# A change to a kernel

A Trainium2 kernel in Tile. Each change is traced through the code before it is run; then its result is given, and at the end why.

## The inputs

From the reference program:

~~~python
D_MODEL = 2048
BATCH = 1
SEQ = 256
DEPTH = 1
PLE_DIM = 256
N_HEADS = 16
HEAD_DIM = 128
D_ATTN = N_HEADS * HEAD_DIM
D_RNN = ((4 * D_MODEL // 3 + 255) // 256) * 256
N_RNN_BLOCKS = 16
RNN_BLOCK = D_RNN // N_RNN_BLOCKS
CONV_WIDTH = 4
LRU_C = 8.0
D_FF = ((8 * D_MODEL + 3 * 256 - 1) // (3 * 256)) * 256
Q_BLOCK = 128
EPS = 1e-6
IN_WIDTHS = (D_RNN, D_RNN, D_ATTN, D_ATTN, D_ATTN, D_MODEL, D_MODEL)
D_IN = sum(IN_WIDTHS)
IN_SPLIT_POINTS = tuple(int(v) for v in np.cumsum(IN_WIDTHS)[:-1])
kernel_name = "hybrid_rglru_stickbreaking_block"
_drawn_inputs = setup_inputs
def setup_inputs(seed: int = 0) -> dict:
    key = jax.random.key(seed)
    ks = jax.random.split(key, 24)
    f32 = jnp.float32
    def nrm(k, shape, fan_in):
        return jax.random.normal(k, shape, f32) * (fan_in ** -0.5)
    def gain(k, shape):
        return 1.0 + 0.02 * jax.random.normal(k, shape, f32)
    u = jax.random.uniform(ks[9], (DEPTH, D_RNN), f32, 0.9, 0.999)
    s = u ** (1.0 / LRU_C)
    lru_lambda = jnp.log(s) - jnp.log1p(-s)
    return {
        "x": jax.random.normal(ks[0], (BATCH, SEQ, D_MODEL), f32),
        "p": jax.random.normal(ks[1], (DEPTH, BATCH, SEQ, PLE_DIM), f32),
        "g_mix": gain(ks[2], (DEPTH, D_MODEL)),
        "w_in": nrm(ks[3], (DEPTH, D_MODEL, D_IN), D_MODEL),
        "conv_w": nrm(ks[4], (DEPTH, CONV_WIDTH, D_RNN), CONV_WIDTH),
        "conv_b": 0.02 * jax.random.normal(ks[5], (DEPTH, D_RNN), f32),
        "w_rg_a": nrm(ks[6], (DEPTH, N_RNN_BLOCKS, RNN_BLOCK, RNN_BLOCK), RNN_BLOCK),
        "b_rg_a": 0.02 * jax.random.normal(ks[7], (DEPTH, D_RNN), f32),
        "w_rg_x": nrm(ks[8], (DEPTH, N_RNN_BLOCKS, RNN_BLOCK, RNN_BLOCK), RNN_BLOCK),
        "b_rg_x": 0.02 * jax.random.normal(ks[10], (DEPTH, D_RNN), f32),
        "lru_lambda": lru_lambda,
        "q_gain": gain(ks[11], (DEPTH, HEAD_DIM)),
        "k_gain": gain(ks[12], (DEPTH, HEAD_DIM)),
        "w_rnn_out": nrm(ks[13], (DEPTH, D_RNN, D_MODEL), D_RNN),
        "w_attn_out": nrm(ks[14], (DEPTH, D_ATTN, D_MODEL), D_ATTN),
        "w_o": nrm(ks[15], (DEPTH, D_MODEL, D_MODEL), D_MODEL),
        "g_ffn": gain(ks[16], (DEPTH, D_MODEL)),
        "w_ffn_gu": nrm(ks[17], (DEPTH, D_MODEL, 2 * D_FF), D_MODEL),
        "w_ffn_down": nrm(ks[18], (DEPTH, D_FF, D_MODEL), D_FF),
        "g_ple": gain(ks[19], (DEPTH, D_MODEL)),
        "w_ple_gate": nrm(ks[20], (DEPTH, D_MODEL, D_MODEL), D_MODEL),
        "w_ple_proj": nrm(ks[21], (DEPTH, PLE_DIM, D_MODEL), PLE_DIM),
    }
def setup_inputs(seed=0):
    import zlib
    import numpy as np
    out = dict(_drawn_inputs(seed))
    spreads = {}
    factors = {'g_mix': 5.507,
     'b_rg_a': 8.0,
     'b_rg_x': 8.0,
     'q_gain': 8.0,
     'k_gain': 8.0,
     'g_ffn': 4.468,
     'g_ple': 64.0,
     'conv_b': 2.697}
    for name, (base, spread) in spreads.items():
        noise = np.random.default_rng([zlib.crc32(name.encode()), seed]).standard_normal(out[name].shape)
        drawn = base * np.exp(spread * noise) if base else spread * noise
        out[name] = __import__('jax').numpy.asarray(drawn.astype(out[name].dtype))
    for name, factor in factors.items():
        out[name] = (out[name] * factor).astype(out[name].dtype)
    return out
~~~

## The kernel

This version passes the check below. Parts that the changes do not touch are left out, as marked.

~~~python
import math
from contextlib import ExitStack, contextmanager, nullcontext
import concourse.bass as bass
import concourse.tile as tile
from concourse import mybir
from concourse._compat import with_exitstack
F32 = mybir.dt.float32
F32R = mybir.dt.float32r
AF = mybir.ActivationFunctionType
ALU = mybir.AluOpType
P = 128
S = 256
D = 2048
DR = 2816
DA = 2048
DFF = 5632
PLE = 256
NB = 16
RB = DR // NB
HD = 128
EPS = 1e-6
KD = D // P
KR = DR // P
NPR = KR // 2
NPD = KD // 2
NHP = 8
FQ = [16, 16, 12]
FQ0 = [0, 16, 32]
NG = 11
A1, A2, A3, A4 = [("S", i, 2) for i in (1, 2, 3, 4)]
B1, B2, B3, B4 = [("S", i, 3) for i in (1, 2, 3, 4)]
FIRST3 = ["11", A1, 6, "T1", A2, 7, "T2", "21", "22", A3, "T3", 8, A4, 9, "T4", 10, 11, 12, 13, 14, 15]
EVEN3 = ["11", A1, 6, "T1", A2, 7, "21", 8, "T2", 9, "22", A3, 10, "T3", 11, A4, 12, "T4", 13, 14, 15]
EVEN4 = ["11", A1, 8, B1, "T1", 9, A2, B2, 10, "21", "T2", 11, "22", A3, 12, B3, "T3", 13, A4, B4, 14, "T4", 15]
LONG = ["11", 8, A1, 9, B1, "T1", 10, A2, 11, B2, "T2", 12, "21", 13, "22", A3, 14, B3, "T3", 15, A4, 16, B4, 17, "T4",
        18, 19, 20, 21]
TWELVE = [("S", 1, 0), ("S", 1, 1), 4, ("S", 2, 0), 5, ("S", 2, 1), 6, ("S", 3, 0), 7, ("S", 3, 1), 8, ("S", 4, 0), 9,
          ("S", 4, 1), 10, 11]
TWO = (0, 1)
FOUR = ("gu", "v", "ro", "qk")
LAST_GROUP = ("pg", 1)
W_BUFS = 4
RAW_AHEAD = 12.0
SUMS_AHEAD = 2
JOINS_AT = (0.0, 1.3, 2.7, 4.0)
TURNED_AT = {"first": (5, 7, 9, 11), "twelve": (4, 6, 8, 10), "even": (9, 11, 13, 15)}
NEG = -1e30
def pairs_of(name):
    if name[:2] == "dn":
        q = int(name[2])
        return [FQ0[q] // 2 + i for i in range(3 if FQ[q] == 16 else 2)]
    return (0, 1, 2, 3) if name in FOUR else (0, 1, 2)
def is_sum(x):
    return isinstance(x, str) or isinstance(x, tuple) and x[0] == "S"
def products(x, two=TWO):
    if isinstance(x, int):
        return [("2", (x, 0), None, 0), ("4", (x, 1), None, 0), ("3", (x, 0), None, 1), ("8", (x, 1), None, 1)]
    bank = {"11": "B", "T1": "5", "T2": "B", "T3": "B", "21": "2", "22": "3", "T4": "4"}
    if isinstance(x, str):
        return [(bank[x], x, p, c) for c, p in enumerate(two)]
    k = {1: ("11", "21"), 2: ("T1", "T2"), 3: ("22", "T3"), 4: ("T4",)}[x[1]]
    return [(bank[y], y, x[2], c) for c, y in enumerate(k)]
C_XR, C_GR, C_Q, C_K, C_V, C_GTR, C_GTA = 0, 22, 44, 60, 76, 92, 108
PC_CW, PC_CB, PC_BA, PC_BX, PC_LAM = 0, 88, 110, 132, 154
PC_GM, PC_GF, PC_GP, PC_QG, PC_KG = 176, 192, 208, 224, 225
NPC = 226
ATT_AT = (2, 7, 11)
ATT_FROM = (-1, 6, 14, 21, 29, 36, 43, 51)
TURN_AT = (None, None, 10, 12, 26, 30, 42, 49)
def rg_k_tiles(j):
    b0 = (P * j) // RB
    b1 = (P * j + P - 1) // RB
    k0 = (RB * b0) // P
    k1 = (RB * (b1 + 1) - 1) // P
    return list(range(k0, k1 + 1))
GATE_R_AT = {9: 2, 10: 3}
def plan():
    out = []
    def dense(w, m, ks, tag=0, nt=2):
        out.append(((w, m, tag), [(w, k, m + e) for k in ks for e in range(nt)]))
    def proj(c0, p):
        dense("in", c0 + 2 * p, range(KD))
    def gates(p):
        t = []
        for w in ("rga", "rgx"):
            for e in range(2):
                t += [(w, k, 2 * p + e) for k in rg_k_tiles(2 * p + e)]
        if len(t) <= 16:
            out.append((("rg", p), t))
        else:
            h = len(t) // 2
            out.append((("rg", p), t[:h]))
            out.append((("rg2", p), t[h:]))
    def block(c0, b):
        out.append((("blk", c0, b), [("in", k, c0 + 4 * b + e) for k in range(KD) for e in range(4)]))
    def tokens(name, g, w, cols, slots):
        for x in slots:
            if isinstance(x, int):
                t = [(w, x, m) for c in cols for m in c]
            elif x[0] == "x":
                t = [("pp", k, m) for k in range(2) for m in cols[x[1]]]
            elif isinstance(x, tuple):
                p = 2 * x[2]
                t = {1: [(p, 0), (p + 1, 0)], 2: [(p + 1, 1), (p, 1)]}.get(x[1], [])
                t = [(w, k, m) for k, c in t for m in cols[c]]
            elif x in ("T2", "T3", "T4"):
                t = []
            else:
                r, c = {"11": (0, 0), "21": (1, 0), "22": (1, 1), "T1": (0, 1)}[x]
                t = [(w, 2 * p + r, m) for p in pairs_of(name)[:2] for m in cols[c]]
            out.append((("tok", name, g, x), t))
    for stage, g, w, c0, c1, slots in HEAD:
        tokens(stage, g, w, [list(range(c, c + 4)) for c in (c0, c1)], slots)
    proj(C_XR, 0)
    proj(C_XR, 1)
    for p in range(NPR):
        proj(C_GR, p)
        if p + 2 < NPR:
            proj(C_XR, p + 2)
        gates(p)
        if p in GATE_R_AT:
            block(C_GTR, GATE_R_AT[p])
    for stage, g, w, c0, c1, slots in TAIL:
        if w is None:
            block(c0, g)
            continue
        tokens(stage, g, w, [list(range(c, c + 4)) for c in (c0, c1)], slots)
    return out
def tail():
    def wide(name, w, slots, c=0):
        return [(name, g, w, c + 8 * g, c + 8 * g + 4, slots[g]) for g in range(2)]
    def blocks(*cs):
        return [("blk", b, None, c, None, None) for c, b in cs]
    def gu(*gs):
        return [("gu", g, "gu", 4 * g, 44 + 4 * g, EVEN4 if g else FIRST3) for g in gs]
    def dn(q):
        k, p = FQ0[q], FQ0[q] // 2
        slots = [x + k if isinstance(x, int) else (*x[:2], x[2] + p) if isinstance(x, tuple) else x
                 for x in (EVEN3 if FQ[q] == 16 else TWELVE)]
        return wide(f"dn{q}", "dn", [slots] * 2)
    x = [("x", 0), ("x", 1)]
    return (wide("ro", "ro", [LONG] * 2) + wide("v", "in", [EVEN4] * 2, C_V)
            + [("qk", b, "in", C_Q + 4 * b, C_K + 4 * b, EVEN4) for b in range(2)]
            + blocks(*[(c, b) for b in (2, 3) for c in (C_Q, C_K)], *[(C_GTA, b) for b in range(4)])
            + wide("ao", "ao", [EVEN3] * 2) + wide("wo", "wo", [FIRST3, EVEN3]) + gu(0, 1, 2, 3) + dn(0) + gu(4, 5, 6, 7) + dn(1)
            + gu(8, 9, 10) + dn(2)
            + wide("pg", "pg", [FIRST3[:-4] + x + FIRST3[-4:]] * 2))
HEAD = [("gtr", 0, "in", C_GTR, C_GTR + 4, list(range(KD)))]
TAIL = tail()
PLAN = plan()
def cuts_of(i, nt):
    if i < 2:
        return [0, 4, 8]
    n = max(1, -(-nt // 8))
    return [round(nt * j / n) for j in range(n + 1)]
CHUNKS = []
OFFS = []
LAST = []
WTOT = 0
for _i, (_k, _t) in enumerate(PLAN):
    _c = cuts_of(_i, len(_t))
    for _a, _b in zip(_c[:-1], _c[1:]):
        CHUNKS.append((_i, _a, _b))
        OFFS.append(WTOT)
        WTOT += P * P * (_b - _a)
    LAST.append(len(CHUNKS))
CHUNK_OF = {PLAN[c[0]][0][1:]: j for j, c in enumerate(CHUNKS) if PLAN[c[0]][0][0] == "tok"}
def dma_order():
    t, took = [0.0], []
    for i, a, b in CHUNKS:
        k = PLAN[i][0]
        t.append(t[-1] + (0.68 * len(products(k[3])) if k[0] == "tok" and is_sum(k[3]) else 0.34 * (b - a)))
    plain, begin = [], {}
    for j, (i, _, _) in enumerate(CHUNKS):
        k = PLAN[i][0]
        if k[0] == "tok" and is_sum(k[3]):
            first = min(j, CHUNK_OF[(*k[1:3], "T2")]) if k[3] == "22" else j
            begin[j] = t[max(0, first - 6)] - RAW_AHEAD
        else:
            begin[j] = t[max(0, plain[-W_BUFS] - 4)] if len(plain) >= W_BUFS else 0.0
            plain.append(j)
    order = sorted(range(len(CHUNKS)), key=lambda j: begin[j])
    at = {j: n for n, j in enumerate(order)}
    upto, m = [0], 0
    for j in range(len(CHUNKS)):
        m = max(m, at[j] + 1)
        upto.append(m)
    return order, upto
DMA_ORDER, DMA_UPTO = dma_order()
HALVES = (1, 3)
SPLIT_BY_HALVES = (4,)
class Stream:
    def __init__(self, tc, w, p32, phl, quad, ahead_dma, ahead_split):
        self.tc, self.nc, self.w, self.quad = tc, tc.nc, w, quad
        self.p32, self.phl = p32, phl
        self.ad, self.asp = ahead_dma, ahead_split
        self.n_dma = self.n_sum = self.n_split = self.pos = 0
        self.last = None
        self.raw, self.sums, self.of, self.parts, self.after = {}, {}, {}, {}, {}
    def dma_to(self, n):
        n = DMA_UPTO[min(n, len(CHUNKS))]
        while self.n_dma < n:
            j = DMA_ORDER[self.n_dma]
            i, a, b = CHUNKS[j]
            c = P * (b - a)
            mode = PLAN[i][0][3] if PLAN[i][0][0] == "tok" else 0
            if is_sum(mode):
                if c:
                    t = self.quad()
                    self.raw[PLAN[i][0][1:]] = t
            else:
                if j in HALVES:
                    t = self.raw[j - 1][1][:, 512:]
                    self.raw[j] = t, None
                else:
                    t = self.p32.tile([P, 1024], F32, tag="w32", name=f"w32_{j}")
                    self.raw[j] = t, t
            if c:
                src = self.w[OFFS[j]:OFFS[j] + P * c].rearrange("(p c) -> p c", p=P)
                with self.tc.issue_after(self.last.ins) if self.last else nullcontext():
                    d = self.last = self.nc.sync.dma_start(t[:, :c], src)
            self.n_dma += 1
            if j in self.after:
                with self.tc.issue_after(d.ins):
                    self.after.pop(j)()
    def summed(self, key):
        *at, mode = key
        r = self.raw
        add = lambda o, a, b: self.nc.vector.tensor_tensor(o, a, b, ALU.add)
        g = lambda m: (*at, m)
        if isinstance(mode, tuple):
            _, i, p = mode
            if i == 2:
                y = r[g(("Y", p))] = self.quad()
                a, b = r.pop(g(("S", 1, p))), r[key]
                add(y[:, :512], a[:, :512], b[:, 512:])
                add(y[:, 512:], y[:, :512], b[:, :512])
                self.joins(b, 512, g(("S", 2, p)), 0)
                return y, 1024
            if i == 3:
                return r.pop(g(("S", 2, p))), 1024
            if i == 4:
                return r.pop(g(("Y", p)))[:, 512:], 512
            return r[key], 1024
        if mode in ("21", "22"):
            return r.pop(key), 1024
        if mode == "11":
            return r[key], 1024
        if mode == "T1":
            t, o = r[g("R")], r[g("12")] = r.pop(g("11")), r.pop(key)
            add(t, t, o)
            self.joins(o, 0, g("22"), 0)
            return t, 1024
        if mode == "T3":
            return r.pop(g("12")), 1024
        if mode == "T4":
            return r.pop(g("R")), 1024
        t = r[g("R")]
        self.dma_to(CHUNK_OF[g("22")] + 1)
        add(t, t, r[g("22")])
        return t, 1024
    def joins(self, t, c, key, a):
        j = CHUNK_OF[key]
        src = self.w[OFFS[j]:OFFS[j] + P * 1024].rearrange("(p c) -> p c", p=P)
        self.nc.gpsimd.dma_start(t[:, c:], src[:, a:a + 1024 - c], accum_op=ALU.add)
    def sum_to(self, n):
        n = min(n, len(CHUNKS))
        self.dma_to(n)
        while self.n_sum < n:
            j = self.n_sum
            k = PLAN[CHUNKS[j][0]][0]
            if k[0] == "tok" and is_sum(k[3]):
                m = k[3]
                b = {"T1": "11", "T2": "T1", "T4": "T2"}.get(m) if isinstance(m, str) else (
                    ("S", 2, m[2]) if m[1] == 4 else None)
                if b is not None and self.of[b] >= self.n_split:
                    return
                self.of[m] = j
                self.sums[j] = self.summed(k[1:])
            self.n_sum += 1
    def split_to(self, n):
        n = min(n, len(CHUNKS))
        while self.n_split < n:
            self.sum_to(self.n_split + 1)
            j = self.n_split
            i, a, b = CHUNKS[j]
            mode = PLAN[i][0][3] if PLAN[i][0][0] == "tok" else 0
            if is_sum(mode):
                t, c = self.sums.pop(j)
            else:
                t, c = self.raw.pop(j)[0], P * (b - a)
            o = 512 * (j in HALVES)
            if not o:
                hi = self.hi = self.phl.tile([P, 1024], F32R, tag="whi", name=f"whi_{j}")
                lo = self.lo = self.phl.tile([P, 1024], F32R, tag="wlo", name=f"wlo_{j}")
            else:
                hi, lo = self.hi, self.lo
            h, l = hi[:, o:o + c], lo[:, o:o + c]
            w = 512 if j in SPLIT_BY_HALVES else c
            for e in range(0, c, w):
                q = slice(e, e + w)
                self.hi_ins = self.nc.scalar.activation(h[:, q], t[:, q], AF.Copy)
                self.lo_ins = self.nc.vector.tensor_tensor(l[:, q], t[:, q], h[:, q].bitcast(F32), ALU.subtract)
            res = self.parts.setdefault(i, [])
            for x in range(c // P):
                s = slice(o + x * P, o + (x + 1) * P)
                res.append((hi[:, s], lo[:, s], hi, lo, o + x * P))
            self.n_split += 1
            g = lambda m: (*PLAN[i][0][1:3], m)
            if mode == "T2":
                self.joins(self.raw[g("R")], 0, g("21"), 0)
            elif isinstance(mode, tuple) and mode[:2] == ("S", 2):
                self.joins(self.raw[g(("Y", mode[2]))], 512, g(("S", 1, mode[2])), 512)
    def need(self, j):
        self.split_to(j + 1)
        self.dma_to(j + 1 + self.asp + self.ad)
        self.split_to(j + 1 + self.asp)
        self.sum_to(j + 1 + self.asp + SUMS_AHEAD)
    def take(self, key):
        i = self.pos
        assert PLAN[i][0] == key, (PLAN[i][0], key)
        self.pos += 1
        return Block(self, i)
class Block:
    def __init__(self, stream, i):
        self.st, self.first, self.n = stream, LAST[i - 1] if i else 0, len(PLAN[i][1])
        self.cuts = [max(CHUNKS[j][2], 1) for j in range(self.first, LAST[i])]
        self.i = i
        self.done = 0
    def columns(self, c):
        return self[4 * c] if len(self.cuts) > 1 else self.st.parts[self.i][4 * c] if self.done else (
            self[0], self.st.parts[self.i][4 * c])[1]
    def chunk(self, c):
        a = self.cuts[c - 1] if c else 0
        return [(x, self[x]) for x in range(a, self.cuts[c])]
    def __getitem__(self, n):
        while self.done == 0 or self.cuts[self.done - 1] <= n:
            self.st.need(self.first + self.done)
            self.done += 1
        return self.st.parts[self.i][n]
@with_exitstack
def tile_hybrid_block(ctx: ExitStack, tc: tile.TileContext, xT: bass.AP, x: bass.AP, pT: bass.AP,
                      prm: bass.AP, w: bass.AP, out: bass.AP):
    nc = tc.nc
    cst = ctx.enter_context(tc.tile_pool(name="cst", bufs=1))
    p32 = ctx.enter_context(tc.tile_pool(name="p32", bufs=W_BUFS))
    phl = ctx.enter_context(tc.tile_pool(name="phl", bufs=5))
    act = ctx.enter_context(tc.tile_pool(name="act", bufs=1))
    stat = ctx.enter_context(tc.tile_pool(name="stat", bufs=2))
    pps = ctx.enter_context(tc.tile_pool(name="pps", bufs=8, space=bass.MemoryType.PSUM))
    NT = {"Q": (31, 1024), "H": (18, 512)}
    cnt = [0]
    def tl(tag, dt=F32):
        cnt[0] += 1
        tag = "H" if tag in "CT" else "Q"
        n, c = NT[tag]
        return act.tile([P, c], dt, tag=tag, name=f"{tag}_{cnt[0]}", bufs=n)
    def psum():
        cnt[0] += 1
        return pps.tile([P, 512], F32, tag="ps", name=f"ps_{cnt[0]}")
    def f32(ap):
        return ap.bitcast(F32)
    def tt(o, a, b, op):
        nc.vector.tensor_tensor(o, a, b, op)
    def stt(o, a, s, b, op0, op1):
        nc.vector.scalar_tensor_tensor(o, a, s, b, op0, op1)
    def actv(o, i, f, **kw):
        nc.scalar.activation(o, i, f, **kw)
    S_ = Stream(tc, w, p32, phl, lambda: tl("X"), 4, 4)
    def load_x(t, i):
        nc.sync.dma_start(t, xT[:, 2 * i:2 * i + 2, :].rearrange("p k s -> p (k s)"))
    gm_sb = cst.tile([P, KD], F32, tag="gm", name="gm_sb")
    nc.scalar.dma_start(gm_sb, prm[:, PC_GM:PC_GM + KD])
    nc.scalar.preload_act_table_set("natural_log_exp_and_others")
    prm_sb = cst.tile([P, NPC], F32, tag="prm", name="prm_sb")
    xt = []
    def next_x():
        t = tl("C")
        load_x(t, len(xt))
        xt.append(t)
    t0 = tl("C")
    xt.append(t0)
    nc.sync.dma_start(t0[:, :256], xT[:, 0, :])
    S_.dma_to(1)
    S_.after = {2 * i + 1: next_x for i in range(1, NPD)}
    S_.dma_to(2)
    nc.sync.dma_start(t0[:, 256:], xT[:, 1, :])
    S_.after[12] = lambda: nc.sync.dma_start(prm_sb, prm)
    S_.dma_to(5)
    def pc(base, j):
        return prm_sb[:, base + j:base + j + 1]
    blank = tl("T", F32R)
    m = nc.vector.memset(blank.bitcast(F32), 0.0)
    warm = psum()
    for i in range(8):
        nc.tensor.matmul(warm, blank[:, :P], blank, start=True, stop=True)
    ones_r = cst.tile([P, P], F32R, tag="onesr", name="ones_r")
    ones = f32(ones_r)
    with tc.issue_after(m.ins):
        nc.vector.memset(ones, 1.0)
    eps_t = cst.tile([P, 1], F32, tag="eps", name="eps_t")
    nc.vector.memset(eps_t, EPS)
    one_t = cst.tile([P, 1], F32, tag="one", name="one_t")
    nc.vector.memset(one_t, 1.0)
    zero_t = cst.tile([P, 1], F32, tag="zero", name="zero_t")
    nc.vector.memset(zero_t, 0.0)
    tmp = tl("T")
    later_r = cst.tile([P, P], F32R, tag="laterr", name="later_r")
    nc.gpsimd.affine_select(tmp[:, :P], ones, [[-1, P]], ALU.is_gt, 0.0, base=0, channel_multiplier=1)
    nc.vector.tensor_copy(later_r, tmp[:, :P])
    zt = tl("T")
    nc.vector.memset(zt[:, :256], 0.0)
    negt = cst.tile([P, 256], F32, tag="neg", name="negt")
    neg = negt.rearrange("p (h q) -> p h q", h=2)
    nc.gpsimd.affine_select(neg, zt[:, :256].rearrange("p (h q) -> p h q", h=2),
                            [[0, 2], [1, P]], ALU.is_gt, NEG, base=0, channel_multiplier=-1)
    ident = cst.tile([P, P], F32, tag="ident", name="ident")
    nc.gpsimd.affine_select(ident, ones, [[-1, P]], ALU.is_equal, 0.0, base=0, channel_multiplier=1)
    def rsqrt_mean(o, ps, n):
        actv(o, ps, AF.Ln, scale=1.0 / n, bias=eps_t)
        actv(o, o, AF.Exp, scale=-0.5)
    rstd = cst.tile([P, 256], F32, tag="rstd", name="rstd")
    def parts(t):
        v = t.rearrange("p (e x s) -> p e x s", e=2, x=2)
        return v[:, :, 0, :], v[:, :, 1, :]
    def pair(t):
        return t.rearrange("p (e s) -> p e s", e=2)
    def split(src, tag):
        t = tl(tag, F32R)
        hi, lo = parts(t)
        actv(hi, pair(src), AF.Copy)
        tt(lo, pair(src), f32(hi), ALU.subtract)
        return t
    def rhs(pairs, k):
        o = (k % 2) * 512
        return pairs[k // 2][:, o:o + 512]
    def mm(ps, wt, x, first, last):
        wide = lambda: nc.tensor.matmul(ps, wt[0], x, start=first, stop=last)
        low = lambda: nc.tensor.matmul(ps[:, :256], wt[1], x[:, :256], start=False, stop=False)
        if first:
            wide()
            low()
        else:
            low()
            wide()
    def mm3(o, wt, xh, xl, start, stop):
        nc.tensor.matmul(o, wt[0], xh, start=start, stop=False)
        nc.tensor.matmul(o, wt[0], xl, start=False, stop=False)
        nc.tensor.matmul(o, wt[1], xh, start=False, stop=stop)
    def evac(o, ps):
        actv(o, ps[:, 256:], AF.Copy)
        tt(o, ps[:, :256], o, ALU.add)
    def dense(key, xs, nt=2, mid=None, pre=None):
        pss = [psum() for _ in range(nt)]
        b = S_.take(key)
        n = b.n // nt
        nc_ = len(b.cuts)
        def wide(x, wt):
            k, e = divmod(x, nt)
            nc.tensor.matmul(pss[e], wt[0], rhs(xs, k), start=(k == 0), stop=(k == n - 1))
        def low(x, wt):
            k, e = divmod(x, nt)
            nc.tensor.matmul(pss[e][:, :256], wt[1], rhs(xs, k)[:, :256], start=False, stop=False)
        for c in range(nc_):
            if pre is not None:
                pre()
            if c == nc_ // 2 and mid is not None:
                mid()
            tiles = b.chunk(c)
            for f in ((low, wide) if c % 2 or c == nc_ - 1 else (wide, low)):
                for x, wt in tiles:
                    f(x, wt)
        return pss
    def dense_sum(key, xs, tag, mid=None, post=None):
        t = tl(tag)
        pss = dense(key, xs, 2, mid)
        if post is not None:
            post()
        for e in range(2):
            evac(t[:, e * 256:e * 256 + 256], pss[e])
        return t
    def in_keys(c0, p):
        return ("in", c0 + 2 * p, 0)
    def norm_parts(x1, acc, first, gain, tag, sq=True):
        t = tl(tag, F32R)
        hi, lo = parts(t)
        for e in range(2):
            s = slice(e * 256, e * 256 + 256)
            g = gain[:, e:e + 1]
            actv(hi[:, e, :], x1[:, s], AF.Identity, scale=g)
            stt(lo[:, e, :], x1[:, s], g, f32(hi[:, e, :]), ALU.mult, ALU.subtract)
        if sq:
            norm_sq(x1, acc, first)
        return t
    def norm_sq(x1, acc, first):
        if first:
            actv(acc, x1, AF.Square)
        else:
            q = tl("T")
            actv(q, x1, AF.Square)
            tt(acc, acc, q, ALU.add)
    def norm_end(acc, r):
        pn = psum()
        for e in range(2):
            nc.tensor.matmul(pn[:, :256], ones, acc[:, e * 256:e * 256 + 256], start=(e == 0),
                             stop=(e == 1))
        rsqrt_mean(r, pn[:, :256], D)
    def scaled(t, r):
        for e in range(2):
            s = slice(e * 256, e * 256 + 256)
            tt(t[:, s], t[:, s], r, ALU.mult)
    pend, todo, deferred = [], [], []
    def later_on(at, f, first=True, tied=True):
        todo.append((at, f, first, tied))
    def run_todo(t):
        due = [x for x in todo if x[0] <= t]
        todo[:] = [x for x in todo if x[0] > t]
        for _, f, _, tied in due:
            with behind_splits() if tied else nullcontext():
                f()
    def tok(pairs, k, t):
        x = rhs(pairs, k)
        return x[:, t * P:t * P + P], x[:, 256 + t * P:384 + t * P]
    def prod(ps, x, wh, wl, start=False, stop=False, goes_on=False):
        nc.tensor.matmul(ps, x[0], wh, start=start, stop=False, skip_group_check=goes_on)
        nc.tensor.matmul(ps, x[0], wl, start=False, stop=False, skip_group_check=goes_on)
        return nc.tensor.matmul(ps, x[1], wh, start=False, stop=stop, skip_group_check=goes_on)
    def half_sums(h, defer=False):
        a11, a21, a12, a22 = (h[:, c * P:c * P + P] for c in range(4))
        q = tl("T")
        s1, s2, s3, s4 = (q[:, c * P:c * P + P] for c in range(4))
        tt(s1, a21, a22, ALU.subtract)
        tt(s2, s1, a11, ALU.subtract)
        tt(s3, a11, a21, ALU.subtract)
        tt(s4, a12, s2, ALU.add)
        t = tl("X", F32R)
        def in_parts():
            actv(t[:, :512], q, AF.Copy)
            tt(t[:, 512:], q, f32(t[:, :512]), ALU.subtract)
        if defer:
            deferred.append(in_parts)
        else:
            in_parts()
        return [(t[:, c * P:c * P + P], t[:, 512 + c * P:640 + c * P]) for c in range(4)]
    cA = cst.tile([P, KR], F32, tag="cA", name="cA")
    cT = cst.tile([P, KR], F32, tag="cT", name="cT")
    def decay_scales():
        lam = prm_sb[:, PC_LAM:PC_LAM + KR]
        sc = [cst.tile([P, KR], F32, tag=f"sc{i}", name=f"sc{i}") for i in range(4)]
# ... lines 550 to 558 left out
        stt(sc[2], sc[2], 1.0, sc[0], ALU.add, ALU.mult)
        nc.vector.tensor_scalar(sc[3], lam, -1.0, 0.0, ALU.mult, ALU.max)
        stt(sc[3], sc[2], 2.0, sc[3], ALU.mult, ALU.add)
        nc.vector.tensor_scalar(cA, sc[3], -8.0, None, ALU.mult)
# ... lines 563 to 565 left out
    def next_xg():
        i = len(xg)
        if i < NPD:
            xg.append(norm_parts(xt[i], None, False, gm_sb[:, 2 * i:2 * i + 2], "A", False))
    for i in range(2):
        with tc.issue_after(m.ins):
            next_xg()
        S_.split_to(2 * i + 2)
    rstd_tok = cst.tile([P, 2], F32, tag="rstdt", name="rstd_tok")
    def x_scales():
        norm_end(acc0, rstd)
        ps = psum()
        for t in range(2):
            nc.tensor.transpose(ps[:, t * P:t * P + P], rstd[:, t * P:t * P + P], ident)
            actv(rstd_tok[:, t:t + 1], ps[:, t * P:t * P + 1], AF.Copy)
    def group(at, pairs, sums, after=None, also=()):
        name, g = at
        slots = [x for n, y, _, _, _, sl in HEAD + TAIL if (n, y) == at for x in sl
                 if isinstance(x, int) or is_sum(x)]
        turned_at = TURNED_AT["twelve" if len(slots) == len(TWELVE) else
                              "first" if slots[2] == 6 and slots[8] == "22" else "even"]
        seq = [(n, q, 0, 512) for n, x in enumerate(slots) for q in products(x, pairs_of(name)[:2])]
        if at == LAST_GROUP:
            k = len(slots) - 4
            rest = [q for q in seq if q[0] >= k]
            seq = [q for q in seq if q[0] < k] + [q for b in "243" for q in rest if q[1][0] == b]
            seq += [(n, (b + f, *q), e, e + 256) for e, f in ((0, "a"), (256, "b")) for n, (b, *q), _, _ in rest
                    if b == "8"]
        first, last = {}, {}
        for i, (_, (b, y, _, _), e, _) in enumerate(seq):
            first.setdefault(b, i)
            last[b, e] = i
            if y in ("11", "T1", "T2", "T3"):
                last[y] = i
        banks, tile_, got = {}, {}, {}
        begin = [0.0]
        for x in slots:
            begin.append(begin[-1] + 0.68 * len(products(x)))
        turns = list(turned_at)
        for i, (n, (b, y, p, c), e0, e1) in enumerate(seq):
            if n not in got:
                if n in also:
                    also[n]()
                run_todo(begin[n])
                while deferred:
                    with behind_splits():
                        deferred.pop(0)()
                if pend and turns and n >= turns[0] and not any(x[2] for x in todo):
                    turns.pop(0)
                    with tc.issue_after(mm_.ins):
                        pend.pop(0)()
                got[n] = S_.take(("tok", name, g, slots[n]))
            if b not in banks:
                banks[b] = psum()
# ... lines 620 to 622 left out
            else:
                o = {"11": tok(pairs, 2 * p, 0), "21": tok(pairs, 2 * p + 1, 0), "22": sums[p][3],
                     "T1": sums[p][0], "T2": sums[p][1], "T3": sums[p][2],
                     "T4": tok(pairs, 2 * p + 1, 1)}[y]
            _, _, hi, lo, w0 = got[n].columns(c)
            s = slice(w0 + e0, w0 + e1)
            mm_ = prod(ps[:, e0:e1], o, hi[:, s], lo[:, s], i == first[b], i in (last[b, e0], last.get(y)),
                 b == "B")
            if y in ("11", "T1", "T2", "T3") and i == last[y]:
                t = tile_[y] = tl("T")
                with tc.issue_after(S_.hi_ins.ins):
                    actv(t, ps, AF.Copy)
                if y == "T3":
                    with tc.issue_after(S_.lo_ins.ins):
                        tt(tile_["T2"], tile_["T1"], tile_["T2"], ALU.subtract)
                        tt(tile_["T1"], tile_["T1"], t, ALU.subtract)
                    if after is not None:
                        after(tile_, begin[n])
        run_todo(1e9)
        tile_["ends"] = [banks[b] for b in ("8a", "8b") if b in banks]
        return [banks[b] for b in "2438"], tile_
    xc, xcs, gel, y, gtr, ysum, xsum = {}, {}, {}, [], [], {}, {}
    def sums(pss, tag="T"):
        t = tl(tag)
        for e in range(2):
            evac(t[:, e * 256:e * 256 + 256], pss[e])
        return t
    def from_x(c0, p, tag, mid=None, post=None, scale=True):
        t = dense_sum(in_keys(c0, p), xg, tag, mid, post)
        if scale:
            scaled(t, rstd)
        return t
# ... lines 655 to 667 left out
    def rnn_g(p):
        g = from_x(C_GR, p, "T")
        gel[p] = g
        return nc.scalar.activation(g, g, AF.Gelu_apprx_tanh)
    def rnn_gates(p):
        i = S_.pos
        wts = S_.take(("rg", p))
        wts = [wts[x] for x in range(wts.n)]
        if PLAN[i + 1][0] == ("rg2", p):
            w2 = S_.take(("rg2", p))
            wts += [w2[x] for x in range(w2.n)]
        n = 0
        pss = []
        for _ in range(2):
            ps = psum()
            for e in range(2):
                ks = rg_k_tiles(2 * p + e)
                for x, k in enumerate(ks):
                    t = rhs(xcs, k)
                    mm3(ps[:, e * 256:e * 256 + 256], wts[n], t[:, :256], t[:, 256:], x == 0,
                        x == len(ks) - 1)
                    n += 1
            pss.append(ps)
# ... lines 691 to 702 left out
        for e in range(2):
            s = slice(e * 256, e * 256 + 256)
            actv(r[:, s], r[:, s], AF.Tanh, scale=cT[:, 2 * p + e:2 * p + e + 1])
        nc.vector.tensor_scalar(r, r, -1.0, 1e-30, ALU.mult, ALU.max)
        yield
        actv(r, r, AF.Sqrt)
# ... lines 709 to 716 left out
        y.append(split(r, "B"))
        if p in pairs_of("ro"):
            ysum[p] = half_sums(r)
    def block(c0, b, step=None):
        pss = [psum() for _ in range(2)]
        wt = S_.take(("blk", c0, b))
        for k in range(KD):
            if step is not None and k % 2 == 0:
                step()
            _, _, hi, lo, o = wt[4 * k]
            for t, ps in enumerate(pss):
                prod(ps, tok(xg, k, t), hi[:, o:o + 512], lo[:, o:o + 512], k == 0, k == KD - 1)
        return pss
    def rs_x(t):
        return rstd_tok[:, t:t + 1]
    def sigmoids(pss, tag):
        ts = [tl(tag) for _ in range(2)]
        for t, ps in enumerate(pss):
            actv(ts[t], ps, AF.Sigmoid, scale=rs_x(t))
        return ts
    @contextmanager
    def behind_splits():
        with tc.issue_after(S_.hi_ins.ins), tc.issue_after(S_.lo_ins.ins):
            yield
    def later(f):
        def run():
            with behind_splits():
                f()
        return run
    def squares_x(i):
        return later(lambda: norm_sq(xt[i], acc0, i == 0))
    also = {max(1, 2 * i - 4): [later(next_xg)] for i in range(2, NPD)}
    for i in range(NPD):
        also.setdefault(2 * i + 1 if i < 7 else 14, []).append(squares_x(i))
    also = {n: (lambda fs: lambda: [f() for f in fs])(fs) for n, fs in also.items()}
    pss = group(("gtr", 0), xg, None, None, also)[0]
    qg = cst.tile([P, 1], F32, tag="qg", name="qg")
    nc.vector.tensor_scalar(qg, pc(PC_QG, 0), 1.0 / math.sqrt(HD), None, ALU.mult)
    def scaled_gates():
        x_scales()
        for b in range(2):
            gtr.append([tl("C") for _ in range(2)])
            for t in range(2):
                actv(gtr[b][t], pss[2 * b + t], AF.Sigmoid, scale=rs_x(t))
# ... lines 761 to 775 left out
        def step():
            if count[0] in (0, 2, 4, 5):
                with behind_splits(), tc.issue_after(gelu.ins):
                    next(parts_, None)
            count[0] += 1
# ... lines 781 to 785 left out
    def whole(at, pairs, sums, also=(), tied=True):
        qs_, t = group(at, pairs, sums, None, also)
        cs = [t[y] for y in ("11", "T3", "T2", "T1")]
        for a, c, q in zip(JOINS_AT, cs, qs_):
            later_on(a if tied else 0.0, (lambda c, q: lambda: tt(c, q, c, ALU.add))(c, q), True, tied)
        return cs
    def parts_sums(pairs, sums, p):
        h = tl("T")
        hi, lo = parts(pairs[p])
        tt(pair(h), f32(hi), f32(lo), ALU.add)
        sums[p] = half_sums(h)
    def last_gate():
        with behind_splits():
            gtr.append(sigmoids(pend_gtr, "C"))
    def next_table():
        with behind_splits():
            nc.scalar.preload_act_table_set("natural_log_exp_and_others")
    n = len(LONG)
    for g in range(2):
        also = {n - 4 + i: (lambda p: lambda: parts_sums(xg, xsum, p))(p) for i, p in enumerate(pairs_of("v"))} if g else {
            8: last_gate, 12: next_table}
        for i, c in enumerate(whole(("ro", g), y, ysum, also)):
            o = gtr[2 * g + i // 2][i % 2]
            later_on(8 + 2.7 * i, (lambda o, c: lambda: tt(o, c, o, ALU.mult))(o, c))
    mix_r = gtr
    vs, vc = [], []
    def next_v():
        c, r = vc.pop(0), rs_x(len(vs) % 2)
        v = tl("B", F32R)
        actv(v[:, :512], c, AF.Identity, scale=r)
        stt(v[:, 512:], c, r, f32(v[:, :512]), ALU.mult, ALU.subtract)
        vs.append(v)
# ... lines 818 to 824 left out
    def head_norms(c0, b, pss, outs=None):
        ss = stat.tile([P, 16], F32, tag="ss", name=f"ss_{c0}_{b}")
# ... lines 827 to 839 left out
    def turn_heads(c0, hp, gain):
        ps = psum()
        b, o = hp // 2, hp % 2 * 256
        for e in range(2):
            for t in range(2):
                nc.tensor.transpose(ps[:, e * 256 + t * P:e * 256 + t * P + P],
                                    heads[c0][b, t][:, o + e * P:o + e * P + P], ident)
        r = tl("X", F32R)
        hi, lo = parts(r)
        actv(hi, pair(ps), AF.Identity, scale=gain)
        stt(lo, pair(ps), gain, f32(hi), ALU.mult, ALU.subtract)
        return r
    def att_t(hp):
        ks[hp] = turn_heads(C_K, hp, pc(PC_KG, 0))
        qs[hp] = turn_heads(C_Q, hp, qg)
    def z3(dt):
        return tl("X", dt)[:, :768]
    def halves(ps1):
        return ps1.rearrange("p (h q) -> p h q", h=2)[:, :, P:]
    def part1(t):
        return t[:, 512:].rearrange("p (h q) -> p h q", h=2)
    def att_z(hp):
        qt, kt_ = qs.pop(hp), ks.pop(hp)
        pss = []
        for kt in range(2):
# ... lines 865 to 873 left out
            pss.append(ps)
        zz = [(pss[0], lambda t: t[:, :512]), (halves(pss[1]), part1)]
        e_, nk = z3(F32), z3(F32)
        for zp, v in zz:
# ... lines 878 to 880 left out
        for zp, v in zz:
            stt(v(nk), zp, 0.0, v(e_), ALU.max, ALU.add)
        nh, nl = z3(F32R), z3(F32R)
        actv(nh, nk, AF.Copy)
# ... lines 885 to 921 left out
    at = {}
# ... lines 923 to 928 left out
    for i, p in enumerate(pairs_of("ao")):
        at.setdefault(61 + i, []).append((lambda p: parts_sums(ost, osum, p), p))
    slot = [0]
    def step():
        run_todo(2.7 * slot[0])
        for f, hp in at.pop(slot[0], ()):
            f(hp)
        slot[0] += 1
    for b in range(2):
        cs = whole(("qk", b), xg, xsum, {17: lambda: att_t(0), 19: lambda: att_t(1)} if b else {
            3 + 2 * i: next_v for i in range(4)})
        for a, c0, c in ((5.4, C_Q, cs[:2]), (8.1, C_K, cs[2:])):
            later_on(a, (lambda c0, b, c: lambda: head_norms(c0, b, c, c))(c0, b, c))
    for b in (2, 3):
        for c0 in (C_Q, C_K):
# ... lines 944 to 973 left out
            def join(o=o, c=gta[2 * g + i // 2][i % 2], m=mix_r[2 * g + i // 2][i % 2]):
                tt(c, o, c, ALU.mult)
                tt(c, c, m, ALU.add)
# ... lines 977 to 979 left out
    ssq = [cst.tile([P, 8], F32, tag=f"ssq{i}", name=f"ssq{i}") for i in range(2)]
    def onto_x1(g):
        def run(tiles, at):
            for n, c in enumerate(("11", "T3", "T2", "T1")):
                o = x1[n % 2][2 * g + n // 2]
                later_on(at + 1.3 + 2.7 * n, (lambda o, t: lambda: tt(o, o, t, ALU.add))(o, tiles[c]), False)
        return run
    def ends_x1(pss, g, i):
        for n, ps in enumerate(pss):
            t, b = n % 2, 2 * g + n // 2
            later_on(max(0.0, JOINS_AT[n] - 1.3), (lambda o, ps: lambda: tt(o, ps, o, ALU.add))(x1[t][b], ps), True, n > 1)
            if i is not None:
                later_on(6.8 + 2.7 * n, (lambda t, b: lambda: squares(i, t, b))(t, b), False)
    def squares(i, t, b):
        q = tl("T")
        actv(q, x1[t][b], AF.Square, accum_out=ssq[i][:, 2 * b + t:2 * b + t + 1])
    def token_scales(i, r):
        v = ssq[i]
        with behind_splits():
            tt(v[:, :4], v[:, :4], v[:, 4:], ALU.add)
            tt(v[:, :2], v[:, :2], v[:, 2:4], ALU.add)
            rsqrt_mean(r, v[:, :2], D)
    def turned(p):
        ps = psum()
        for e in range(2):
            b, c = divmod((2 * p + e) * P, 512)
            for t in range(2):
                o = e * 256 + t * P
                nc.tensor.transpose(ps[:, o:o + P], x1[t][b][:, c:c + P], ident)
        return ps
    def next_h(hs, sums, p, gcol):
        def run():
            ps = turned(p)
            g = prm_sb[:, gcol + 2 * p:gcol + 2 * p + 2]
            if p in pairs_of("gu" if hs is hg else "pg"):
                h = tl("T")
                for e in range(2):
                    s = slice(e * 256, e * 256 + 256)
                    actv(h[:, s], ps[:, s], AF.Identity, scale=g[:, e:e + 1])
                hs.append(split(h, "B"))
                sums[p] = half_sums(h, True)
            else:
                hs.append(norm_parts(ps, None, False, g, "B", False))
        return run
    hg, hsum = [], {}
    rs1 = cst.tile([P, 2], F32, tag="rs1", name="rs1")
    rs2 = cst.tile([P, 2], F32, tag="rs2", name="rs2")
# ... lines 1027 to 1035 left out
    summed = [p for q in range(3) for p in pairs_of(f"dn{q}")]
    def gu(g):
        also = {13: lambda: token_scales(0, rs1)} if g == 0 else {}
        c11, c21, c12, c22 = whole(("gu", g), hg, hsum, also)
        def gated(c, s_, t):
            def run():
                actv(s_, s_, AF.Silu, scale=rs1[:, t:t + 1])
                stt(c, c, rs1[:, t:t + 1], s_, ALU.mult, ALU.mult)
            return run
# ... lines 1045 to 1064 left out
    def down(q, g):
        ends_x1(group((f"dn{q}", g), acts, asum, onto_x1(g))[0], g, 1 if q == 2 else None)
        if q == 2:
            for p in range(4 * g, 4 * g + 4):
                pend.append(next_h(h3, sum3, p, PC_GP))
# ... lines 1070 to 1072 left out
    for name, g, _, _, _, _ in TAIL:
        if name == "gu":
            gu(g)
        elif name[:2] == "dn":
            down(int(name[2]), g)
    pts = [split(pt, "X")]
    pp = []
    def embedded(g):
        def run():
            for b in range(2):
                w_ = S_.take(("tok", "pg", g, ("x", b)))[0]
                for t in range(2):
                    ps = psum()
                    for k in range(2):
                        s = slice(k * 512, k * 512 + 512)
                        prod(ps, tok(pts, k, t), w_[2][:, s], w_[3][:, s], k == 0, k == 1)
                    t_ = tl("T")
                    actv(t_, ps, AF.Copy)
                    pp.append(t_)
        return run
    for g in range(2):
        qs_, t_ = group(("pg", g), h3, sum3, also={len(FIRST3) - 4: embedded(g)} | (
            {} if g else {13: lambda: token_scales(1, rs2)}))
        for n, (q, c) in enumerate(zip(qs_, ("11", "T3", "T2", "T1"))):
            t, b, c, ps = n % 2, 2 * g + n // 2, t_[c], pp.pop(0)
            def finish(s=slice(0, 512), t=t, b=b, o=c, ps=ps):
                actv(o[:, s], o[:, s], AF.Sigmoid, scale=rs2[:, t:t + 1])
                tt(o[:, s], ps[:, s], o[:, s], ALU.mult)
                tt(o[:, s], o[:, s], x1[t][b][:, s], ALU.add)
                nc.sync.dma_start(out[t * P:t * P + P, b * 512 + s.start:b * 512 + s.stop], o[:, s])
            if g == 0:
                later_on(JOINS_AT[n], (lambda c, q: lambda: tt(c, q, c, ALU.add))(c, q))
                later_on(6.8 + 2.7 * n, finish)
                continue
# ... lines 1107 to 1109 left out
            for i, ps_ in enumerate(t_["ends"] if n == 3 else []):
                s = slice(256 * i, 256 * i + 256)
                tt(c[:, s], ps_[:, s], c[:, s], ALU.add)
                finish(s)
    assert S_.pos == len(PLAN) and not todo and not pend and not deferred
def _pack_weights(np, mats):
    blocks = []
    for j, a, e in CHUNKS:
        tiles = PLAN[j][1][a:e]
        b = np.empty((P, len(tiles), P), np.float32)
        for i, (wn, k, m) in enumerate(tiles):
            b[:, i, :] = mats[wn][k * P:(k + 1) * P, m * P:(m + 1) * P]
        blocks.append(b.reshape(-1))
    return np.concatenate(blocks)
def kernel(x, p, g_mix, w_in, conv_w, conv_b, w_rg_a, b_rg_a, w_rg_x, b_rg_x, lru_lambda,
# ... lines 1125 to 1130 left out
    def arr(a):
        return np.asarray(a)
    def block_diag(wb):
        wb = arr(wb)[0]
        full = np.zeros((DR, DR), np.float32)
        for n in range(NB):
            full[n * RB:(n + 1) * RB, n * RB:(n + 1) * RB] = wb[n]
        return full
    mats = {"in": arr(w_in)[0], "rga": block_diag(w_rg_a), "rgx": block_diag(w_rg_x),
            "ro": arr(w_rnn_out)[0], "ao": arr(w_attn_out)[0], "wo": arr(w_o)[0],
            "gu": arr(w_ffn_gu)[0], "dn": arr(w_ffn_down)[0], "pg": arr(w_ple_gate)[0],
            "pp": arr(w_ple_proj)[0]}
    def cols(v):
        return arr(v).reshape(-1, P).T
# ... lines 1145 to 1148 left out
    def feat_major(a, kt):
        return np.ascontiguousarray(a.T.reshape(kt, P, S).transpose(1, 0, 2))
# ... lines 1151 to 1155 left out
    for name, a in ins:
        arrays[f"in_{name}_dram"] = a
        args.append(nc.dram_tensor(f"in_{name}_dram", a.shape, mybir.dt.from_np(a.dtype),
                                   kind="ExternalInput").ap())
    args.append(nc.dram_tensor("out_0_dram", (S, D), F32, kind="ExternalOutput").ap())
# ... lines 1161 to 1166 left out
~~~

## The check

Each version is built for the chip and then run in the instruction-level simulator with its race detector on. The run must end, and the outputs must be finite and agree with the reference within bounds. A version can fail by a data race, a semaphore race, a deadlock, NaN or inf, wrong values, a read of memory that it has not written, or a refusal by the build. The simulator fills memory that was never written with NaN and refuses most reads of bytes that still belong to an earlier tile. Tile gives a tile its slot at its first write; tiles of one tag take their slots in the order in which the code first writes them, while other ready work may be reordered; a deadlock over slots is found when the kernel is built.

## Change 1, to the kernel above

~~~diff
--- before.py
+++ after.py
@@ -39,9 +39,10 @@
 TWO = (0, 1)
 FOUR = ("gu", "v", "ro", "qk")
 LAST_GROUP = ("pg", 1)
-W_BUFS = 4
+W_BUFS = 3
+SPLIT_BUFS = 6
 RAW_AHEAD = 12.0
-SUMS_AHEAD = 2
+SUMS_AHEAD = 1
 JOINS_AT = (0.0, 1.3, 2.7, 4.0)
 TURNED_AT = {"first": (5, 7, 9, 11), "twelve": (4, 6, 8, 10), "even": (9, 11, 13, 15)}
 NEG = -1e30
@@ -175,9 +176,9 @@
         k = PLAN[i][0]
         if k[0] == "tok" and is_sum(k[3]):
             first = min(j, CHUNK_OF[(*k[1:3], "T2")]) if k[3] == "22" else j
-            begin[j] = t[max(0, first - 6)] - RAW_AHEAD
+            begin[j] = t[max(0, first - SPLIT_BUFS - 1)] - RAW_AHEAD
         else:
-            begin[j] = t[max(0, plain[-W_BUFS] - 4)] if len(plain) >= W_BUFS else 0.0
+            begin[j] = t[max(0, plain[-W_BUFS] - SPLIT_BUFS + 1)] if len(plain) >= W_BUFS else 0.0
             plain.append(j)
     order = sorted(range(len(CHUNKS)), key=lambda j: begin[j])
     at = {j: n for n, j in enumerate(order)}
@@ -344,11 +345,11 @@
     nc = tc.nc
     cst = ctx.enter_context(tc.tile_pool(name="cst", bufs=1))
     p32 = ctx.enter_context(tc.tile_pool(name="p32", bufs=W_BUFS))
-    phl = ctx.enter_context(tc.tile_pool(name="phl", bufs=5))
+    phl = ctx.enter_context(tc.tile_pool(name="phl", bufs=SPLIT_BUFS))
     act = ctx.enter_context(tc.tile_pool(name="act", bufs=1))
     stat = ctx.enter_context(tc.tile_pool(name="stat", bufs=2))
     pps = ctx.enter_context(tc.tile_pool(name="pps", bufs=8, space=bass.MemoryType.PSUM))
-    NT = {"Q": (31, 1024), "H": (18, 512)}
+    NT = {"Q": (30, 1024), "H": (18, 512)}
     cnt = [0]
     def tl(tag, dt=F32):
         cnt[0] += 1
@@ -366,7 +367,7 @@
         nc.vector.scalar_tensor_tensor(o, a, s, b, op0, op1)
     def actv(o, i, f, **kw):
         nc.scalar.activation(o, i, f, **kw)
-    S_ = Stream(tc, w, p32, phl, lambda: tl("X"), 4, 4)
+    S_ = Stream(tc, w, p32, phl, lambda: tl("X"), 3, SPLIT_BUFS - 1)
     def load_x(t, i):
         nc.sync.dma_start(t, xT[:, 2 * i:2 * i + 2, :].rearrange("p k s -> p (k s)"))
     gm_sb = cst.tile([P, KD], F32, tag="gm", name="gm_sb")
~~~

### Trace

1. The hunks in order:
   - `W_BUFS` 4→3 resizes pool `p32`, tag `w32`. `SPLIT_BUFS = 6` is new. `SUMS_AHEAD` goes 2→1.
   - In `dma_order`, `first - 6` becomes `first - 7`, and `plain[-4] - 4` becomes `plain[-3] - 5`. This alters `DMA_ORDER`, `DMA_UPTO` and the host's stream only in time, not in `OFFS`.
   - `phl` goes from 5 to 6 slots, for tags `whi` and `wlo`.
   - `NT["Q"]` goes from 31 to 30 slots of 1024 fp32. Every `tl` tag outside "C" and "T" shares them.
   - `Stream(..., 4, 4)` becomes `(..., 3, 5)`.

2. Space in SBUF. A `[P, 1024]` fp32 tile takes 4096 bytes per partition. `p32` loses 4096, `Q` loses 4096, and `phl` gains one `whi` and one `wlo`, which is 8192. The net change is 0 bytes, so the total stays where it was.

3. Split distance against `phl`. `need(j)` now calls `split_to(j + 6)`, so chunks j to j+5 are split before the products of chunk j. That is six tiles for six slots. Before, j to j+4 were five for five.
   - In `rnn_gates` all of `("rg", p)` is fetched before any product. Each `rg_k_tiles` spans at most two blocks, 352 rows, hence at most 4 tiles. So there are at most 16 tiles, in two chunks.
   - Fetching the second chunk splits up to j+6. That is seven tiles in six slots, and the seventh waits for products of chunk j that do not read it.
   - The lines between there and the gates' outputs are partly left out. The excess is one, and nothing printed makes those products depend on the seventh split.

4. Does the last group hold too many split chunks? `LAST_GROUP` keeps four final chunks alive for bank order "243" and then the halves. Four of six slots suffice, and `split_to` is clipped at `len(CHUNKS)`.

5. `w32` with 3 slots. On entry to `need(j)` the splits traced reach j+4. Where `DMA_ORDER` keeps the chunk order, `dma_to(j + 9)` reaches j+8, so unsplit plain chunks are there at most j+5 to j+8, four in three slots. The fourth DMA waits for the split of j+5, which the next `split_to` traces and which needs only the slot of chunk j-1. The HALVES chunks reuse `raw[j - 1]` and take no further tile. A plain DMA is also sorted to the time at which the third plain chunk before it is split, `plain[-3] - 5`, which matches the new split distance. No cycle shows here.

6. `SUMS_AHEAD`: `sum_to(j + 1 + 5 + 1)` equals the former `j + 1 + 4 + 2`, both j+7. The guard `self.of[b] >= self.n_split` still returns before an in-place sum whose previous form is unsplit. Values are untouched.

7. `Q` with 30 slots: how many must live at once? Take `whole(("ro", 0), y, ysum, ...)`, whose slots are `LONG`. Tiles held throughout g = 0:
   - `xg`: NPD = 8 tiles from `norm_parts(..., "A", False)`, read later by the v and qk groups.
   - `y`: NPR = 11 tiles from `split(r, "B")`, all read again by g = 1.
   - `ysum`: `pairs_of("ro")` is (0, 1, 2, 3), and `half_sums` gives each one `tl("X", F32R)`. That is 4, read again by g = 1.

   The sum is 8 + 11 + 4 = 23. "A", "B" and "X" all map to "Q".

8. Quads of the stream within that group. Chunks for which `is_sum` holds, with 8 tiles, take `self.quad()`, one Q tile each: "11", A1, B1, "T1", A2, B2, "21", "22". `tokens` gives "T2", "T3", "T4" and the S3 and S4 slots no tiles, so they take no quad. The sum for each S2 takes one more: `y = r[g(("Y", p))] = self.quad()`. Lifetimes:
   - "11" becomes `r[g("R")]` and is popped at "T4".
   - The tile of "T1" becomes `r[g("12")]` and is popped at "T3".
   - A2 and B2 are popped at A3 and B3, `return r.pop(g(("S", 2, p))), 1024`.
   - YA and YB are popped at A4 and B4.
   - A1 and B1 are last read in the sums of A2 and B2, and can be free by then.
   - "22" is read by `add(t, t, r[g("22")])` in the sum of "T2", and kept until its own split.
   - "21" is kept until its own split.

9. Is there an instant at which all of these are needed? `LONG` orders ..., A2, 11, B2, "T2", 12, "21", 13, "22", A3, 14, B3, "T3", ... When "21" is split, R, 12, A2, YA, B2 and YB all still await later splits. "22" is already written, since "T2" was summed with it and "T2" is split before "21". The tile of "21" itself makes eight. So 23 + 8 = 31 slots are required, exactly the former count and one above 30.

10. Can another order free one of the 31 earlier? Each of the six pairs-and-sums tiles and "22" is freed by a split that comes after the split of "21" in chunk order. Splits write `whi` and `wlo` tiles, and tiles of one tag are first written in code order, so "22" or A3 cannot be split ahead of "21". Freeing a `y` or `ysum` tile needs the products of g = 1. Those need split chunks further on in the stream, after g = 0. `xg` is needed further on still. Could A2 and YA be one tile? `summed` takes a fresh quad for Y and keeps `r[key]`, so they are two. Could "T1" share R's slot? `r[g("R")], r[g("12")] = r.pop("11"), r.pop(key)` keeps both.

11. With 30 slots, the last of the eight quads to be first written waits for a release. If that is "21", its DMA waits; its split waits on the DMA; every later split waits on that split; every possible release waits on a later split. If an earlier quad is held up instead by further Q tiles, the same chain closes. `DMA_ORDER` only permutes loads and removes none of the eight. The left-out lines could add Q tiles but cannot lower this count.

12. Weighing. Space, `phl`, `w32` and the sum distances close. The Q ring needs 31 live tiles in the first ro group and has 30, on every schedule. The forecast is a deadlock over slots, found when the kernel is built.

Verdict before the run: it deadlocks (chance of passing: 6 in 100).

### Result

The version deadlocked.

~~~text
DeadlockException: Deadlock detected!
Tile Q_220_4047 (needed by I-4048, InstTensorTensor from kernel.py::230) is waiting for a slot of tag 'Q' of pool 'act' (bufs=30); all of that tag's slots are held by Q_110_1939, Q_112_1947, Q_126_2232, Q_140_2493, Q_154_2778, Q_168_3063, Q_17_194, Q_182_3348, Q_193_3616, Q_199_3724, Q_19_226, Q_208_3887, Q_209_3930, Q_210_3933, Q_211_3969, Q_214_4003, Q_215_4009, Q_219_4039, Q_22_273, Q_25_319, Q_27_363, Q_29_407, Q_62_1060, Q_64_1068, Q_78_1353, Q_80_1361, Q_8_125, Q_94_1646, Q_96_1654, Q_9_136.
If the tiles on a line above must be live at the same time, raise bufs= for their tag or give some of them another tag.
  line 1162, in kernel: with _tile.TileContext(nc, schedule_with_timeline_sim=True) as tc:
~~~

## Trying a fix

Steps 7 to 11 found it: the message's 30 holders of `Q` match 23 lasting tiles plus seven quads, and `Q_220_4047`, likely the second Y, is the thirty-first. `NT` set it off. Slot 31 returns; its 4096 bytes come from `wlo`, keeping six `whi` tiles.

~~~diff
--- before.py
+++ after.py
@@ -294,5 +294,5 @@
             if not o:
                 hi = self.hi = self.phl.tile([P, 1024], F32R, tag="whi", name=f"whi_{j}")
-                lo = self.lo = self.phl.tile([P, 1024], F32R, tag="wlo", name=f"wlo_{j}")
+                lo = self.lo = self.phl.tile([P, 1024], F32R, tag="wlo", name=f"wlo_{j}", bufs=SPLIT_BUFS - 1)
             else:
                 hi, lo = self.hi, self.lo
@@ -350,5 +350,5 @@
     stat = ctx.enter_context(tc.tile_pool(name="stat", bufs=2))
     pps = ctx.enter_context(tc.tile_pool(name="pps", bufs=8, space=bass.MemoryType.PSUM))
-    NT = {"Q": (30, 1024), "H": (18, 512)}
+    NT = {"Q": (31, 1024), "H": (18, 512)}
     cnt = [0]
     def tl(tag, dt=F32):
~~~

In the first ro group 23 + 8 = 31 tiles now fit, and space is unchanged: one `Q` slot more, one `wlo` less. The low part of chunk j+5 now waits for the products of chunk j, as in the passing kernel; work tied behind splits is traced before `take`, so no cycle shows. In `rnn_gates` two low parts wait instead of one. The earlier quad loads may still crowd `Q` in attention, whose lines are partly left out. A pass is likelier than not. Chance of passing: 73 in 100.

The patched version passed the check.

The run confirms that 31 `Q` slots, paid for with one `wlo` slot, pass; the patched version was not run on a chip. The patch cures the fault and gives up the sixth `wlo` buffer, so low parts run one chunk less ahead. No run shows that the `wlo` hunk was needed. Not all work tied behind splits precedes `take`: `with tc.issue_after(S_.lo_ins.ins):` is traced after the products of "T3".

## Why change 1 failed

The rule that decides the case is one slot for each tile of a tag that must be live at once, with first writes in code order. It comes from the message and the settled behaviour of Tile. Before the change the first ro group was protected by a `Q` ring with exactly as many slots as its fullest instant needs, and none to spare.

On a chip. The build stops while the instructions are being ordered, so no program exists and nothing reaches a chip.

The trace in hindsight. The forecast was right. Steps 7 to 9 decided it, and their count holds.

Step 11 left open which quad would wait. The message shows an InstTensorTensor, so it is a sum's first write and not the DMA of "21" that the step worked through first; its second branch covers this. The tile is likely a Y tile, met earlier than the instant counted in step 9, with the same total.

Steps 3 and 5 raised doubts about `phl` and `w32`. The message names neither. The patched version keeps six `whi` slots and `W_BUFS = 3`, and these held in the check; with five `wlo` slots it does not test six. Step 3 leaned partly on left-out lines.

To carry over. When a change takes a slot from a tag, count the tiles of that tag that must be live at once at the fullest point, including those that early loads and sums into fresh tiles take, and compare with the new number.
